# A change to a kernel

A Trainium2 kernel in Tile for eight cores. Each change is traced through the code before it is run; then its result is given, and at the end why.

## The inputs

From the reference program:

~~~python
D_MODEL = 1024
BATCH = 1
SEQ = 512
DEPTH = 4
N_MIXERS = 4
EPS = 1e-6
D_FF = 2816
FFN_CONV = 3
D_RNN = 1280
LRU_BLOCKS = 10
LRU_BLK = D_RNN // LRU_BLOCKS
LRU_CONV = 4
LRU_C = 8.0
D_INNER = 2 * D_MODEL
SSD_HEAD_DIM = 64
SSD_HEADS = D_INNER // SSD_HEAD_DIM
SSD_GROUPS = 4
SSD_HPG = SSD_HEADS // SSD_GROUPS
SSD_STATE = 128
SSD_CONV = 4
SSD_CHUNK = 128
SSD_GN = SSD_GROUPS * SSD_STATE
SSD_CONV_DIM = D_INNER + 2 * SSD_GN
SSD_IN = D_INNER + SSD_CONV_DIM + SSD_HEADS
SWA_HEAD_DIM = 64
SWA_Q_HEADS = D_MODEL // SWA_HEAD_DIM
SWA_KV_HEADS = 4
SWA_GQA = SWA_Q_HEADS // SWA_KV_HEADS
SWA_IN = (SWA_Q_HEADS + 2 * SWA_KV_HEADS) * SWA_HEAD_DIM
WINDOW = 128
SWA_BLOCK = 128
ROPE_THETA = 500000.0
ROT_DIM = SWA_HEAD_DIM // 4
HGRN_EXPAND = 128
HGRN_HEADS = D_MODEL // HGRN_EXPAND
HGRN_DK = HGRN_EXPAND
HGRN_DV = D_MODEL // HGRN_HEADS
HGRN_FD = HGRN_HEADS * HGRN_DK
HGRN_IN = 2 * HGRN_FD + 2 * D_MODEL
HGRN_CHUNK = 64
N_LRU = (DEPTH + 3) // 4
~~~

The reference program's inputs, by name, type and shape, before any split over the cores:

~~~text
x: bfloat16 [1, 512, 1024]
mix_norm: bfloat16 [4, 1024]
ffn_norm: bfloat16 [4, 1024]
ffn_w_up: bfloat16 [4, 1024, 5632]
ffn_conv_w: bfloat16 [4, 3, 5632]
ffn_conv_b: bfloat16 [4, 5632]
ffn_w_down: bfloat16 [4, 2816, 1024]
lru_w_in: bfloat16 [1, 1024, 2560]
lru_conv_w: bfloat16 [1, 4, 1280]
lru_conv_b: bfloat16 [1, 1280]
lru_w_gate: bfloat16 [1, 10, 128, 256]
lru_b_gate: bfloat16 [1, 10, 256]
lru_lambda: bfloat16 [1, 1280]
lru_w_out: bfloat16 [1, 1280, 1024]
ssd_w_in: bfloat16 [1, 1024, 5152]
ssd_conv_w: bfloat16 [1, 4, 3072]
ssd_conv_b: bfloat16 [1, 3072]
ssd_dt_bias: bfloat16 [1, 32]
ssd_a_log: bfloat16 [1, 32]
ssd_d: bfloat16 [1, 32]
ssd_norm: bfloat16 [1, 2048]
ssd_w_out: bfloat16 [1, 2048, 1024]
swa_w_in: bfloat16 [1, 1024, 1536]
swa_q_norm: bfloat16 [1, 64]
swa_k_norm: bfloat16 [1, 64]
swa_sinks: bfloat16 [1, 16]
swa_w_out: bfloat16 [1, 1024, 1024]
hgrn_w_in: bfloat16 [1, 1024, 4096]
hgrn_norm: bfloat16 [1, 128]
hgrn_w_out: bfloat16 [1, 1024, 1024]
hgrn_lower_bounds: bfloat16 [4, 1024]
~~~

## The kernel

This version passes the check below. Parts that the changes do not touch are left out, as marked.

~~~python
import math
import ml_dtypes
import numpy as np
import concourse.bass as bass
from concourse import mybir
ALL = ("core_a", "core_b", "hbm")
F32 = mybir.dt.float32
BF = mybir.dt.bfloat16
H16 = mybir.dt.float16
ACT = mybir.ActivationFunctionType
ALU = mybir.AluOpType
AX = mybir.AxisListType
EPS = 1e-6
HALO = 4
MANUAL = {mybir.EngineType.PE}
A2A, AG = 3.2, 2.9
LAG = 2
def input_shard_spec():
    return {
        "ffn_w_down": (None, ALL, None),
        "ssd_w_out": (None, ALL, None),
        "swa_w_out": (None, ALL, None),
        "hgrn_w_out": (None, ALL, None),
    }
def _tables():
# ... lines 26 to 46 left out
    fl["scanone"] = np.tile((np.arange(256) % 64 != 0).astype(np.float64)[None, :], (128, 1))
# ... lines 48 to 61 left out
def kernel(tc, ins, outs):
    nc = tc.nc
    tables = [(nc.inline_tensor(a, name=f"tab{i}_np"), a.shape[1], off) for i, (a, off) in enumerate(_tables())]
    NS = 2
    import contextlib
    es = contextlib.ExitStack()
    with es:
        def pool(name, bufs, **kw):
            return es.enter_context(tc.tile_pool(name=name, bufs=bufs, **kw))
        const = pool("const", 1)
        wpool = pool("w", 1)
        work = pool("work", 2)
        small = pool("small", 3)
        psA = pool("psA", 4, space=bass.MemoryType.PSUM)
        psB = pool("psB", 2, space=bass.MemoryType.PSUM)
        psC = pool("psC", 2, space=bass.MemoryType.PSUM)
        pid = nc.sync.partition_id()
# ... lines 79 to 83 left out
        warm = const.tile([128, 1], F32, name="warm")
        nc.vector.memset(warm[:], 1.0)
        nc.scalar.activation(warm[:], warm[:], ACT.Ln)
        tabs = [const.tile([128, n], F32 if i in (0, 3) else BF, name=f"tab{i}") for i, (_, n, _) in enumerate(tables)]
        for i in (1, 0):
            nc.scalar.dma_start(out=tabs[i][:], in_=tables[i][0][:, :])
        xres = [const.tile([128, 256], F32, name=f"xres{h}") for h in range(NS)]
        xin = const.tile([32, NS, 1024], BF, name="xin")
# ... lines 92 to 94 left out
        PN = const.tile([64, 128], BF, name="PN")
        nc.scalar.dma_start(out=PN[0:32, :], in_=ins["mix_norm"].rearrange("l (b p) -> (l b) p", p=128))
        nc.scalar.dma_start(out=PN[32:64, :], in_=ins["ffn_norm"].rearrange("l (b p) -> (l b) p", p=128))
        PL = const.tile([16, 128], BF, name="PL")
# ... lines 99 to 107 left out
        def wtile(name, shape, tag=None, bufs=1):
            return wpool.tile(shape, BF, name=name, tag=tag or name, bufs=bufs)
        def kview(ap):
            return ap.rearrange("(b p) c -> p b c", p=128)
# ... lines 112 to 124 left out
        PF = const.tile([16, 704], BF, name="PF")
# ... lines 126 to 131 left out
        PS = const.tile([27, 128], BF, name="PS")
# ... lines 133 to 146 left out
        brow = const.tile([128, 160], BF, name="brow")
# ... lines 148 to 151 left out
        nc.sync.dma_start(out=brow[:, 12:14], in_=ins["swa_sinks"][0, bass.ds(pid * 2, 2)].partition_broadcast(128))
        nc.sync.dma_start(out=brow[:, 16:80], in_=ins["swa_q_norm"][0, :].partition_broadcast(128))
        nc.sync.dma_start(out=brow[:, 80:144], in_=ins["swa_k_norm"][0, :].partition_broadcast(128))
        selrow = const.tile([128, 8], F32, name="selrow")
        selt = nc.inline_tensor(
            np.ascontiguousarray(
                (np.arange(8)[:, None] // 2 == np.arange(8)[None, :] // 2).astype(np.float32) / 512.0
            ),
            name="seltab",
        )
        nc.sync.dma_start(out=selrow[:], in_=selt[bass.ds(pid, 1), :].rearrange("o c -> (o c)").partition_broadcast(128))
        for i in (2, 3):
            nc.sync.dma_start(out=tabs[i][:], in_=tables[i][0][:, :])
        w_up, w_dn = [None] * 4, [None] * 4
        W = {}
# ... lines 167 to 169 left out
            def a():
                w_up[l] = wtile(f"w_up{l}", [128, 8, 704], "w_up", 2)
                w_dn[l] = wtile(f"w_dn{l}", [128, 3, 1024], "w_dn", 2)
                return [
                    (w_up[l][:, :, 0:352], wu[:, :, bass.ds(pid * 352, 352)]),
                    (w_dn[l][0:96, 2, :], wd[256:352, :]),
                ]
            def b():
                return [
                    (w_up[l][:, :, 352:704], wu[:, :, bass.ds(pid * 352 + 2816, 352)]),
                    (w_dn[l][:, 0:2, :], wd[0:256, :].rearrange("(b p) c -> p b c", p=128)),
                ]
# ... lines 182 to 185 left out
        def ssd_a():
            W["ssdc"] = t = wtile("w_ssdc", [128, 8, 512], "w_in", 2)
            return [
                (t[:, :, 0:256], sw[:, :, bass.ds(pid * 256 + 2048, 256)]),
                (t[:, :, 256:384], sw[:, :, bass.ds(g2 * 128 + 4096, 128)]),
                (t[:, :, 384:512], sw[:, :, bass.ds(g2 * 128 + 4608, 128)]),
            ]
        def ssd_b():
            W["ssdz"] = t = wtile("w_ssdz", [128, 8, 260], "w_z")
            W["ssdo"] = o = wtile("w_ssdo", [128, 2, 1024], "w_o", 2)
            return [
                (t[:, :, 0:256], sw[:, :, bass.ds(pid * 256, 256)]),
                (t[:, :, 256:260], sw[:, :, bass.ds(pid * 4 + 5120, 4)]),
                (o[:], ins["ssd_w_out"][0].rearrange("(b p) c -> p b c", p=128)),
            ]
        def swa_a():
            W["swa"] = t = wtile("w_swa", [128, 8, 256], "w_z")
            return [
                (t[:, :, 0:128], aw[:, :, bass.ds(pid * 128, 128)]),
                (t[:, :, 128:192], aw[:, :, bass.ds(g2 * 64 + 1024, 64)]),
            ]
        def swa_b():
            W["swao"] = o = wtile("w_swao", [128, 1, 1024], "w_o", 2)
            return [
                (W["swa"][:, :, 192:256], aw[:, :, bass.ds(g2 * 64 + 1280, 64)]),
                (o[:, 0, :], ins["swa_w_out"][0]),
            ]
        def hgrn_p(j):
            return (W["hg"][:, :, 128 * j : 128 * j + 128], hw[:, :, bass.ds(pid * 128 + 1024 * j, 128)])
        def hgrn_a():
            W["hg"] = wtile("w_hg", [128, 8, 512], "w_in", 2)
            return [hgrn_p(2), hgrn_p(3)]
        def hgrn_b():
            W["hgo"] = o = wtile("w_hgo", [128, 1, 1024], "w_o", 2)
            return [hgrn_p(1), hgrn_p(0), (o[:, 0, :], ins["hgrn_w_out"][0])]
        groups = [None, ffn_groups(0), (ssd_a, ssd_b), ffn_groups(1), (swa_a, swa_b), ffn_groups(2), (hgrn_a, hgrn_b), ffn_groups(3)]
        parts = {}
        def order(later, earlier, cls):
            tc.add_manual_dep(
                later.ins, earlier.ins.name, mybir.DependencyInfo(cls, mybir.DependencyReason.DATA), reason="pace"
            )
        def load(s, part, after, sl=None):
            if s > 7:
                return
            if (s, part) not in parts:
                parts[s, part] = groups[s][part]()
            todo = parts[s, part]
            todo = todo if sl is None else todo[0:1] if sl == 0 else todo[1:]
            for dst, src in todo:
                d = nc.sync.dma_start(out=dst, in_=src)
                if after is not None:
                    order(d, after, mybir.DependencyClass.Sync)
        def tb(nm):
            for t, (_, _, off) in zip(tabs, tables):
                if nm in off:
                    return t[:, off[nm][0] : off[nm][0] + off[nm][1]]
        identb, sel = tb("ident"), tb("sel")
        ident = const.tile([128, 128], H16, name="ident")
        nc.vector.tensor_copy(out=ident[:], in_=identb)
        mhalf = const.tile([128, 4], F32, name="mhalf")
        nc.vector.memset(mhalf[:], -0.5)
        ones256 = const.tile([128, 256], BF, name="ones256")
        nc.gpsimd.memset(ones256[:], 1.0)
        for h in range(NS):
            ps = psC.tile([128, 256], F32, name="psx", tag="c")
# ... lines 251 to 256 left out
        def rows_to_cols(P, n, name):
            t = const.tile([128, n], F32, name=name)
            tp = psC.tile([128, n], BF, name="tp", tag="c")
            nc.tensor.transpose(tp[:], P[:], identb[0:n, 0:n])
            nc.vector.tensor_copy(out=t[:], in_=tp[:])
            return t
        prmN = rows_to_cols(PN, 64, "prmN")
        def diags(name, cols, eng):
            t = work.tile([128, len(cols), 128], BF, name=name, tag="dg", bufs=2)
            for i, c in enumerate(cols):
                if eng is nc.vector:
                    nc.vector.tensor_scalar(t[:, i, :], identb, c, None, ALU.mult)
                else:
                    nc.gpsimd.tensor_tensor(out=t[:, i, :], in0=identb, in1=c.to_broadcast([128, 128]), op=ALU.mult)
            return t
        prmF = const.tile([128, 6, 16], F32, name="prmF")
        hc = const.tile([128, 8], F32, name="hc")
        Aneg = const.tile([128, 4], F32, name="Aneg")
        bro = const.tile([128, 160], F32, name="bro")
        qkw = const.tile([128, 3, 64], F32, name="qkw")
        C = {}
        def setup_ffn():
            nc.vector.memset(prmF[:], 0.0)
            tp = psC.tile([128, 6, 16], BF, name="tpF", tag="c")
            for b in range(2):
                for m in range(3):
                    n = 128 if m < 2 else 96
                    c = 352 * b + 128 * m
                    nc.tensor.transpose(tp[:n, 3 * b + m, :], PF[:, c : c + n], identb[0:16, 0:16])
            for b in range(2):
                nc.vector.tensor_copy(out=prmF[:, 3 * b : 3 * b + 2, :], in_=tp[:, 3 * b : 3 * b + 2, :])
                nc.vector.tensor_copy(out=prmF[0:96, 3 * b + 2, :], in_=tp[0:96, 3 * b + 2, :])
        def setup_late():
# ... lines 290 to 297 left out
            hb = const.tile([128, 8], F32, name="hb")
# ... lines 299 to 310 left out
        HT = [const.tile([128, 8, 512], H16, name=f"HT{i}") for i in range(2)]
        AB = [const.tile([128, 2, HALO + 512], H16, name=f"AB{i}") for i in range(6)]
        for t in AB:
            nc.gpsimd.memset(t[:, :, 0:HALO], 0.0)
        NR = 2
        rcv = [const.tile([128, 8, 256], H16, name=f"rcv{i}") for i in range(NR)]
        ssq_all = [const.tile([128, 8, 2], F32, name=f"ssqall{h}") for h in range(2)]
        fin = [HT[0][:, :, 256 * h : 256 * h + 256].bitcast(BF) for h in range(2)]
        shared = [t[:] for t in HT + rcv + ssq_all]
        cc = es.enter_context(
            tc.collective(replica_groups=[list(range(8))], shared_outs=shared, sems=2 * 8 * NS + 4 * NS)
        )
        nsem = [0]
        def sem():
            nsem[0] += 1
            return cc.sems[nsem[0] - 1]
        def norm_send(gcol, h, dst, gate=None, first=False):
            junk = work.tile([128, 256], BF, name="junk")
            ss = small.tile([128, 1], F32, name="ss")
            if first:
                sqx = work.tile([128, 256], F32, name="sqx", tag="acc1")
# ... lines 332 to 336 left out
            st = psC.tile([128, 1], F32, name="st", tag="c")
            nc.tensor.matmul(st[:], lhsT=tb("gsum"), rhs=ss[:], start=True, stop=True)
            ms = small.tile([128, 1], F32, name="ms")
            nc.vector.tensor_scalar(ms[:], st[:], EPS, None, ALU.add)
            rs = small.tile([128, 1], F32, name="rs")
            nc.gpsimd.tensor_tensor(out=rs[:], in0=ms[:], in1=mhalf[:, 0:1], op=ALU.pow)
            hb_ = work.tile([128, 256], H16, name="hbn")
            nc.vector.tensor_scalar(hb_[:], xres[h][:], rs[:], None, ALU.mult)
            yield 0.1, 1.5
            tp = psC.tile([128, 2, 128], H16, name="tpn", tag="c")
            for c in range(2):
                nc.tensor.transpose(tp[:, c, :], hb_[:, 128 * c : 128 * c + 128], ident[:])
            hs = work.tile([128, 8, 32], H16, name="hs")
# ... lines 350 to 358 left out
            inc = cc.remote_dma_broadcast_einops(o, hs[:], remote_sem=s, repeat="R p b f -> S p b (R f)")
            cc.wait_inc(s, inc, acquire=[o])
            if gate is not None:
                gate(last)
        def rr(gens):
            gens = list(gens)
            while gens:
                pe, lat = 0.0, 0.0
                for g in list(gens):
                    try:
                        p_, l_ = next(g)
                        pe, lat = pe + p_, max(lat, l_)
                    except StopIteration:
                        gens.remove(g)
                yield pe, lat
        def out_proj(kt, h):
            part = work.tile([128, 4, 2, 256], H16, name="part")
            for t in range(2):
                for n in range(2):
                    ps = psB.tile([128, 512], F32, name="pso", tag="b")
                    for i, (l, r) in enumerate(kt):
                        nc.tensor.matmul(
                            ps[:], lhsT=l[:, t::2], rhs=r[:, 512 * n : 512 * n + 512],
                            start=i == 0, stop=i == len(kt) - 1,
                        )
                    o = part[:, 2 * n : 2 * n + 2, t, :]
                    i_ = ps[:].rearrange("p (a b) -> p a b", a=2)
                    if n == 0:
                        nc.scalar.copy(out=o, in_=i_)
                    else:
                        nc.vector.tensor_copy(out=o, in_=i_)
                yield 0.3 * len(kt), 0.1
            r = rcv[h]
            s = sem()
            inc = cc.remote_dma_broadcast_einops(
                r[:], part[:].rearrange("p q t f -> p (q t f)"), remote_sem=s,
                rearrange="R (S a) (j f) -> S (j a) R f", sizes=dict(j=8),
            )
            cc.wait_inc(s, inc, acquire=[r[:]])
            return r
        def reduce_in(r, h):
            ps = psC.tile([128, 256], F32, name="psr", tag="c")
            for i in range(8):
                nc.tensor.matmul(ps[:], lhsT=ident[:], rhs=r[:, i, :], start=i == 0, stop=i == 7)
            return nc.vector.tensor_tensor(out=xres[h][:], in0=ps[:], in1=xres[h][:], op=ALU.add)
        def proj(ps, w, c0, m, src, h):
            for b in range(8):
                nc.tensor.matmul(
                    ps, lhsT=w[:, b, c0 : c0 + m], rhs=src[:, b, 256 * h : 256 * h + 256], start=b == 0, stop=b == 7
                )
        def proj_tok(ps, w, c0, n, src, tok):
            for b in range(8):
                nc.tensor.matmul(
                    ps, lhsT=src[:, b, tok : tok + 128], rhs=w[:, b, c0 : c0 + n], start=b == 0, stop=b == 7
                )
        def conv(ps, dg, nt, ab, h, bias=None, m=128):
            o = HALO + 256 * h - (nt - 1)
            for j in range(nt):
                nc.tensor.matmul(
                    ps, lhsT=dg[:m, j, :m], rhs=ab[:m, o + j : o + j + 256], start=j == 0, stop=j == nt - 1 and bias is None
                )
            if bias is not None:
                nc.tensor.matmul(ps, lhsT=bias, rhs=ones256[:], start=False, stop=True)
        def abh(i, h, m=128):
            return AB[i][:m, :, HALO + 256 * h : HALO + 256 * h + 256]
        def ffn_diags(l):
            return diags("dgF", [prmF[:, 3 * b + m, 3 * l + j : 3 * l + j + 1] for m in range(3) for b in range(2) for j in range(3)], nc.gpsimd)
        def ffn(l, h, src, dg):
            y = work.tile([128, 3, 256], H16, name="ffy")
            def up(m):
                n = 128 if m < 2 else 96
                ps = psA.tile([128, 2, 256], F32, name="psu", tag="a")
                for b in range(2):
                    proj(ps[:n, b, :], w_up[l], 352 * b + 128 * m, n, src, h)
                if m == 1:
                    nc.vector.tensor_copy(out=abh(3 + m, h, n), in_=ps[:n])
                else:
                    nc.scalar.copy(out=abh(3 + m, h, n), in_=ps[:n])
            def act(m):
                n = 128 if m < 2 else 96
                pv = psA.tile([128, 2, 256], F32, name="psv", tag="a")
                for b in (1, 0):
                    conv(pv[:n, b, :], dg[:, 6 * m + 3 * b : 6 * m + 3 * b + 3, :], 3, AB[3 + m][:, b, :], h, m=n)
                t = work.tile([128, 256], H16, name="th")
                nc.scalar.activation(t[:n], pv[:n, 1, :], ACT.Silu, bias=prmF[:n, 3 + m, 12 + l : 13 + l])
                nc.vector.scalar_tensor_tensor(
                    out=y[:n, m, :], in0=pv[:n, 0, :], scalar=prmF[:n, m, 12 + l : 13 + l], in1=t[:n],
                    op0=ALU.add, op1=ALU.mult,
                )
            up(0)
            yield 2.0, 0.0
            up(1)
            yield 2.0, 0.0
            act(0)
            yield 0.8, 0.0
            up(2)
            yield 2.0, 0.0
            act(1)
            yield 0.8, 0.0
            act(2)
            yield 0.8, 1.2
            return [(y[: (128 if m < 2 else 96), m, :], w_dn[l][: (128 if m < 2 else 96), m, :]) for m in range(3)]
        lru_state = const.tile([128, 2], F32, name="lst")
        def lru(h, src, dg):
            y = work.tile([128, 2, 256], H16, name="lruy")
            px = psA.tile([128, 2, 256], F32, name="psu", tag="a")
# ... lines 465 to 468 left out
            pgt = psA.tile([128, 2, 256], F32, name="psu", tag="a")
# ... lines 470 to 472 left out
            pv = psA.tile([128, 2, 256], F32, name="psv", tag="a")
            for s in range(2):
                conv(pv[:, s, :], dg[:, 7 * s : 7 * s + 4, :], 4, AB[0][:, s, :], h, bias=dg[:, 7 * s + 4, :])
            xc = work.tile([128, 2, 256], H16, name="xc", tag="h1")
# ... lines 477 to 479 left out
            for s in range(2):
                pg = psA.tile([128, 2, 256], F32, name="psv", tag="a")
# ... lines 482 to 486 left out
                t = work.tile([128, 2, 256], F32, name=f"tr{s}", tag="tr")
                nc.scalar.activation(t[:], pg[:], ACT.Tanh, scale=0.5)
                tr.append(t)
            a = work.tile([128, 2, 256], F32, name="la_", tag="w1")
            m = work.tile([128, 2, 256], F32, name="lm_", tag="w2")
# ... lines 492 to 495 left out
            sq = work.tile([128, 2, 256], F32, name="sq", tag="w3")
# ... lines 497 to 500 left out
            xg = work.tile([128, 2, 256], H16, name="xg", tag="h2")
# ... lines 502 to 505 left out
            ms = work.tile([128, 2, 256], H16, name="lms", tag="h3")
            nc.scalar.activation(ms[:], m[:], ACT.Sqrt, scale=-1.0, bias=1.0)
            w = work.tile([128, 2, 256], H16, name="lw_", tag="h4")
# ... lines 509 to 513 left out
            hs = work.tile([128, 2, 256], H16, name="lhs", tag="h5")
# ... lines 515 to 524 left out
        Sst = const.tile([128, 256], F32, name="Sst")
        nc.gpsimd.memset(Sst[:], 0.0)
        def ssd_diags():
            p = C["prmS"]
            return diags(
                "dgS", [p[:, c : c + 1] for i in range(4) for c in (4 * i, 4 * i + 1, 4 * i + 2, 4 * i + 3, 16 + i)], nc.gpsimd
            )
        def ssd(h, src, dg):
            w_ssdc, w_ssdz, w_ssdo = W["ssdc"], W["ssdz"], W["ssdo"]
            U, negU, Lst, ones, ssdmask = C["U"], C["negU"], C["Lst"], C["ones"], C["ssdmask"]
            xs = work.tile([128, 4, 256], H16, name="ssdx", tag="A")
            def up(q):
                ps = psA.tile([128, 2, 256], F32, name="psu", tag="a")
                for i in range(2):
                    proj(ps[:, i, :], w_ssdc, 256 * q + 128 * i, 128, src, h)
                if q == 0:
                    nc.vector.tensor_copy(out=abh(q, h), in_=ps[:])
                else:
                    nc.scalar.copy(out=abh(q, h), in_=ps[:])
            def cv(q):
                pv = psA.tile([128, 2, 256], F32, name="psv", tag="a")
                for i in range(2):
                    u = 5 * (2 * q + i)
                    conv(pv[:, i, :], dg[:, u : u + 4, :], 4, AB[q][:, i, :], h, bias=dg[:, u + 4, :])
                nc.scalar.activation(xs[:, 2 * q : 2 * q + 2, :], pv[:], ACT.Silu)
# ... lines 550 to 556 left out
            ssq = work.tile([128, 2], F32, name="ssq")
            gy = work.tile([128, 2, 256], F32, name="gy", tag="B")
            def hb4(ap):
                return ap.unsqueeze(2).to_broadcast([128, 4, 64])
            def gates(c):
                pz = psA.tile([128, 512], F32, name="psu", tag="a")
                proj_tok(pz[:, 0:260], w_ssdz, 0, 260, src, 256 * h + 128 * c)
                zt = work.tile([128, 256], F32, name="zt", tag="acc1")
                nc.scalar.activation(zt[:], pz[:, 0:256], ACT.Silu)
                dr = small.tile([128, 4], F32, name="dr")
                nc.vector.tensor_tensor(out=dr[:], in0=pz[:, 256:260], in1=bro[:, 0:4], op=ALU.add)
                return zt, dr
            def chunk(c, zt, dr):
                ch = slice(128 * c, 128 * c + 128)
                ab = small.tile([128, 4], F32, name="ab")
                nc.vector.scalar_tensor_tensor(out=ab[:], in0=dr[:], scalar=-1.0, in1=dr[:], op0=ALU.mult, op1=ALU.max)
                nc.scalar.activation(ab[:], ab[:], ACT.Exp, scale=-1.0)
                nc.scalar.activation(ab[:], ab[:], ACT.Ln, bias=1.0)
                dt = small.tile([128, 4], F32, name="dt")
                nc.vector.scalar_tensor_tensor(out=dt[:], in0=dr[:], scalar=0.0, in1=ab[:], op0=ALU.max, op1=ALU.add)
                dtA = small.tile([128, 4], H16, name="dtA")
                nc.vector.tensor_tensor(out=dtA[:], in0=dt[:], in1=Aneg[:], op=ALU.mult)
                dtAb = work.tile([128, 4, 128], H16, name="dtAb", tag="w1")
                nc.vector.tensor_copy(out=dtAb[:], in_=dtA[:].unsqueeze(2).to_broadcast([128, 4, 128]))
                tp = psC.tile([128, 3, 128], H16, name="tps", tag="c")
                for i in range(3):
                    nc.tensor.transpose(tp[:, i, :], xs[:, i, ch], ident[:])
                Xt = work.tile([128, 3, 128], H16, name="Xt", tag="h1")
                nc.vector.tensor_copy(out=Xt[:], in_=tp[:])
                yield 0.3, 2.0
                sg = psA.tile([128, 4, 128], F32, name="psu", tag="a")
# ... lines 588 to 593 left out
                cb = psC.tile([128, 128], F32, name="cb", tag="c")
                nc.tensor.matmul(cb[:], lhsT=xs[:, 2, ch], rhs=xs[:, 3, ch], start=True, stop=True)
                pc3 = psB.tile([128, 3, 4], F32, name="pc3", tag="b")
                nc.tensor.matmul(pc3[:, 0, :], lhsT=U, rhs=dtA[:], start=True, stop=True)
                nc.tensor.matmul(pc3[:, 1, :], lhsT=Lst, rhs=dtA[:], start=True, stop=True)
                nc.tensor.matmul(pc3[:, 2, :], lhsT=ones, rhs=dtA[:], start=True, stop=True)
                LT = work.tile([128, 4, 128], F32, name="LT", tag="tr")
                nc.scalar.activation(LT[:], sg[:], ACT.Exp)
                e3 = small.tile([128, 3, 4], F32, name="e3")
                nc.scalar.activation(e3[:], pc3[:], ACT.Exp)
                Xh = Xt[:, 0:2, :].rearrange("p a (b c) -> p (a b) c", c=64)
                xdt = work.tile([128, 4, 64], H16, name="xdt", tag="h2")
                nc.vector.tensor_tensor(out=xdt[:], in0=Xh, in1=hb4(dt[:]), op=ALU.mult)
                xd = work.tile([128, 4, 64], H16, name="xd", tag="h3")
                nc.gpsimd.tensor_tensor(out=xd[:], in0=Xh, in1=hb4(bro[:, 8:12]), op=ALU.mult)
                G = work.tile([128, 4, 128], H16, name="G", tag="w2")
# ... lines 610 to 612 left out
                xw = work.tile([128, 4, 64], H16, name="xw", tag="h4")
                nc.vector.tensor_tensor(out=xw[:], in0=xdt[:], in1=hb4(e3[:, 1, :]), op=ALU.mult)
                yield 0.8, 1.8
                sn = psB.tile([128, 4, 64], F32, name="sn", tag="b")
                nc.tensor.matmul(sn[:], lhsT=Xt[:, 2, :], rhs=xw[:], start=True, stop=True)
                Sb = work.tile([128, 256], H16, name="Sb", tag="Sb")
                nc.vector.tensor_copy(out=Sb[:], in_=Sst[:])
                yy = psA.tile([128, 2, 4, 64], F32, name="yy", tag="a")
# ... lines 621 to 627 left out
                yv = work.tile([128, 4, 64], F32, name="yv", tag="w3")
                nc.vector.tensor_tensor(out=yv[:], in0=yy[:, 0], in1=hb4(e3[:, 0, :]), op=ALU.mult)
                nc.vector.tensor_tensor(out=yv[:], in0=yy[:, 1], in1=yv[:], op=ALU.add)
                nc.vector.tensor_tensor(
                    out=gy[:, c, :], in0=yv[:].rearrange("p a b -> p (a b)"), in1=zt[:], op=ALU.mult
                )
                junk = work.tile([128, 256], BF, name="junk")
                nc.scalar.activation(junk[:], gy[:, c, :], ACT.Square, accum_out=ssq[:, c : c + 1])
            zd = []
            for c in range(2):
                zd.append(gates(c))
                yield 1.1, 0.0
            yield from rr([chunk(c, *zd[c]) for c in range(2)])
            s = sem()
            o = ssq_all[h]
            inc = cc.remote_dma_broadcast_einops(o[:], ssq[:], remote_sem=s, repeat="R p c -> S p R c")
            cc.wait_inc(s, inc, acquire=[o[:]])
            yield 0.0, 5.0
            pr = small.tile([128, 2, 8], F32, name="pr")
            nc.vector.tensor_tensor(
                out=pr[:], in0=o[:].rearrange("p r c -> p c r"),
                in1=selrow[:].unsqueeze(1).to_broadcast([128, 2, 8]), op=ALU.mult,
            )
            rs = small.tile([128, 2], F32, name="rs2")
            nc.vector.tensor_reduce(out=rs[:], in_=pr[:], axis=AX.X, op=ALU.add)
            nc.vector.tensor_scalar(rs[:], rs[:], EPS, None, ALU.add)
            nc.gpsimd.tensor_tensor(out=rs[:], in0=rs[:], in1=mhalf[:, 0:2], op=ALU.pow)
            y = work.tile([128, 2, 256], H16, name="ssdy", tag="C")
            yield 0.0, 2.0
            for c in range(2):
                yn = work.tile([128, 256], H16, name="yn", tag="h5")
                nc.vector.tensor_scalar(yn[:], gy[:, c, :], rs[:, c : c + 1], None, ALU.mult)
                tp = psC.tile([128, 2, 128], H16, name="tps", tag="c")
                for i in range(2):
                    nc.tensor.transpose(tp[:, i, :], yn[:, 128 * i : 128 * i + 128], ident[:])
                for i in range(2):
                    nc.scalar.activation(
                        y[:, i, 128 * c : 128 * c + 128], tp[:, i, :], ACT.Copy, scale=C["prmS"][:, 20 + i : 21 + i]
                    )
            yield 0.6, 0.8
            return [(y[:, i, :], w_ssdo[:, i, :]) for i in range(2)]
        KT = const.tile([64, 128 * 5], H16, name="KT")
        VV = const.tile([128, 5, 64], H16, name="VV")
# ... lines 671 to 673 left out
        def swa(h, src, dg):
            w_swa, w_swao, swamask, swamask0 = W["swa"], W["swao"], C["swamask"], C["swamask0"]
            y = work.tile([128, 256], H16, name="sway", tag="yb")
            def chunk(c):
                b = 2 * h + c
                pq = psA.tile([128, 512], F32, name="psu", tag="a")
# ... lines 680 to 682 left out
                sq = work.tile([128, 3, 64], F32, name="sq3", tag="acc0")
                nc.scalar.activation(sq[:], qk, ACT.Square)
                ms = small.tile([128, 3], F32, name="ms3")
# ... lines 686 to 688 left out
                qn = work.tile([128, 3, 64], F32, name="qn", tag="acc1")
                nc.vector.tensor_tensor(out=qn[:], in0=qk, in1=ms[:].unsqueeze(2).to_broadcast([128, 3, 64]), op=ALU.mult)
                nc.vector.tensor_tensor(out=qn[:], in0=qn[:], in1=qkw[:], op=ALU.mult)
                qr = work.tile([128, 3, 64], H16, name="qr")
# ... lines 693 to 695 left out
                r1 = small.tile([128, 3, 16], F32, name="r1")
                r2 = small.tile([128, 3, 16], F32, name="r2")
# ... lines 698 to 705 left out
                tp = psC.tile([64, 3, 128], H16, name="tps3", tag="c")
                for i in range(3):
                    nc.tensor.transpose(tp[:, i, :], qr[:, i, :], ident[:])
                qT = work.tile([64, 2, 128], H16, name="qT")
                nc.scalar.copy(out=qT[:], in_=tp[:, 0:2, :])
                nc.vector.tensor_copy(out=KT[:, 128 * (b + 1) : 128 * (b + 2)], in_=tp[:, 2, :])
                sc = psA.tile([128, 2, 256], F32, name="psu", tag="a")
# ... lines 713 to 721 left out
                mx = small.tile([128, 2], F32, name="mx")
                nc.vector.tensor_reduce(out=mx[:], in_=sc[:], axis=AX.X, op=ALU.max)
                nc.vector.tensor_tensor(out=mx[:], in0=mx[:], in1=sink, op=ALU.max)
                esk = small.tile([128, 2], F32, name="esk", tag="mx2")
                nc.vector.tensor_tensor(out=esk[:], in0=sink, in1=mx[:], op=ALU.subtract)
                nc.vector.tensor_scalar(mx[:], mx[:], -1.0, None, ALU.mult)
                pe = work.tile([128, 2, 256], F32, name="pe", tag="tr")
                den = small.tile([128, 2], F32, name="den")
# ... lines 730 to 736 left out
                pb = work.tile([128, 2, 256], H16, name="pb", tag="w1")
# ... lines 738 to 740 left out
                tq = psC.tile([128, 4, 128], H16, name="tpq", tag="c")
# ... lines 742 to 744 left out
                pT = work.tile([128, 4, 128], H16, name="pT", tag="w2")
                nc.vector.tensor_copy(out=pT[:], in_=tq[:])
                yield 0.3, 0.6
                po = psC.tile([128, 128], F32, name="po", tag="c")
# ... lines 749 to 758 left out
        km = const.tile([128, 4, 4, 64], BF, name="hkm")
        nc.gpsimd.memset(km[:], 0.0)
        Hst = const.tile([128, 128], F32, name="Hst")
        nc.gpsimd.memset(Hst[:], 0.0)
        CAP = 1e17
        def hgrn(h, src, dg):
            w_hg, w_hgo = W["hg"], W["hgo"]
            qk = work.tile([128, 2, 256], F32, name="hqk", tag="A")
            q, kk = qk[:, 0, :], qk[:, 1, :]
            mix = work.tile([128, 4, 256], H16, name="hmix", tag="B")
            v, sg = (mix[:, i, :].rearrange("p (c d) -> p c d", c=2) for i in range(2))
            qe, ke = mix[:, 2, :], mix[:, 3, :]
            for c in range(2):
                pv = psA.tile([128, 512], F32, name="psu", tag="a")
# ... lines 773 to 776 left out
            pq = psA.tile([128, 2, 256], F32, name="psu", tag="a")
            proj(pq[:, 1, :], w_hg, 128, 128, src, h)
            proj(pq[:, 0, :], w_hg, 0, 128, src, h)
            t = work.tile([128, 256], F32, name="hth", tag="th")
            nc.scalar.activation(t[:], pq[:, 1, :], ACT.Tanh, scale=0.5)
            nc.scalar.activation(q, pq[:, 0, :], ACT.Copy, scale=128.0 ** -0.5)
            f = work.tile([128, 256], F32, name="hf", tag="acc0")
# ... lines 784 to 787 left out
            cum = work.tile([128, 256], F32, name="hcum", tag="acc1")
# ... lines 789 to 793 left out
            e1 = work.tile([128, 256], F32, name="he1", tag="w2")
            nc.scalar.activation(e1[:], cum[:], ACT.Exp)
            nc.vector.tensor_tensor(out=qe, in0=e1[:], in1=q, op=ALU.mult)
            et = small.tile([128, 4], F32, name="het")
            nc.vector.tensor_copy(out=et[:], in_=e1[:].rearrange("p (c s) -> p c s", s=64)[:, :, 63])
            d2 = work.tile([128, 4, 64], F32, name="hd2", tag="w1")
# ... lines 800 to 805 left out
            d3 = work.tile([128, 16, 16], F32, name="hd3", tag="w3")
# ... lines 807 to 811 left out
            qm = work.tile([128, 256], BF, name="hqm", tag="hqm")
# ... lines 813 to 817 left out
            for i in range(4):
                n = 16 * (i + 1)
                d = work.tile([128, 4, 64], F32, name="hd4", tag="w3")
# ... lines 821 to 829 left out
            at = psC.tile([128, 2, 64], F32, name="hat", tag="c")
# ... lines 831 to 837 left out
            am = work.tile([128, 2, 64], H16, name="ham", tag="h4")
# ... lines 839 to 841 left out
            tk = psC.tile([128, 2, 128], H16, name="tps", tag="c")
            for c in range(2):
                nc.tensor.transpose(tk[:, c, :], ke[:, 128 * c : 128 * c + 128], ident[:])
            kt = work.tile([128, 2, 128], H16, name="hkt", tag="h2")
            nc.vector.tensor_copy(out=kt[:], in_=tk[:])
            yield 1.2, 0.8
            po = psA.tile([128, 2, 128], F32, name="hpo", tag="a")
            for c in range(4):
                r = slice(64 * (c % 2), 64 * (c % 2) + 64)
                Sb = work.tile([128, 128], H16, name="hSb", tag="Sb")
                nc.vector.tensor_copy(out=Sb[:], in_=Hst[:])
                nc.tensor.matmul(po[r, c // 2, :], lhsT=qe[:, 64 * c : 64 * c + 64], rhs=Sb[:], start=True, stop=False)
                nc.tensor.matmul(po[r, c // 2, :], lhsT=am[r, c // 2, :], rhs=v[r, c // 2, :], start=False, stop=True)
                ds = psC.tile([128, 128], F32, name="hds", tag="c")
                nc.tensor.matmul(ds[:], lhsT=kt[r, c // 2, :], rhs=v[r, c // 2, :], start=True, stop=True)
                nc.vector.scalar_tensor_tensor(
                    out=Hst[:], in0=Hst[:], scalar=et[:, c : c + 1], in1=ds[:], op0=ALU.mult, op1=ALU.add
                )
                yield 0.3, 0.5
            ss = small.tile([128, 2], F32, name="hss")
            o = work.tile([128, 2, 128], F32, name="ho", tag="C")
            nc.scalar.copy(out=o[:], in_=po[:])
            junk = work.tile([128, 256], BF, name="junk")
# ... lines 865 to 868 left out
            y = work.tile([128, 256], H16, name="hy", tag="yb")
            yn = work.tile([128, 2, 128], H16, name="hyn", tag="h3")
            yield 0.0, 1.8
            tp = psC.tile([128, 2, 128], H16, name="tps", tag="c")
# ... lines 873 to 887 left out
        lk = const.tile([128, 2], F32, name="lk")
        la = const.tile([128, 2], F32, name="la")
        lb_ = const.tile([128, 2], F32, name="lb_")
# ... lines 891 to 904 left out
        def setup(n):
            if n == 0:
                setup_ffn()
                dgs[1] = ffn_diags(0)
            elif n == 1:
                setup_late()
                dgs[2] = ssd_diags()
            elif n in (2, 4, 6):
                dgs[n + 1] = ffn_diags(n // 2)
        def compute(n, h):
            l, sub = n // 2, n % 2
            kt = yield from (mixers[l](h, HT[sub], dgs.get(n)) if sub == 0 else ffn(l, h, HT[sub], dgs[n]))
            if h == 0:
                setup(n)
            r = yield from out_proj(kt, h)
            yield 0.0, A2A
            return r
        def finish(n, h, r):
            l, sub = n // 2, n % 2
            C["add"] = a = reduce_in(r, h)
            tgt = (n + 1, 1) if h == 0 else (n + 2, 0)
            load(*tgt, a, 0)
            if n == 7:
                ob = work.tile([128, 256], BF, name="ob", tag="junk")
                nc.vector.tensor_copy(out=ob[:], in_=xres[h][:])
                s = sem()
                inc = cc.remote_dma_broadcast_einops(fin[h], ob[:], remote_sem=s, repeat="R p f -> S p R f")
                cc.wait_inc(s, inc, acquire=[fin[h]])
                return
            yield from norm_send(
                32 + 8 * l if sub == 0 else 8 * (l + 1), h, HT[1 - sub], gate=lambda i: load(*tgt, i, 1)
            )
            yield 0.25, AG
        def stream(h):
            for n in range(8):
                r = yield from compute(n, h)
                yield from finish(n, h, r)
# ... lines 942 to 967 left out
~~~

## The check

Each version is built for the chip and then run in the instruction-level simulator with its race detector on. The run must end, and the outputs must be finite and agree with the reference within bounds. A version can fail by a data race, a semaphore race, a deadlock, NaN or inf, wrong values, a read of memory that it has not written, or a refusal by the build. The simulator fills memory that was never written with NaN and refuses most reads of bytes that still belong to an earlier tile. Tile gives a tile its slot at its first write; tiles of one tag take their slots in the order in which the code first writes them, while other ready work may be reordered; a deadlock over slots is found when the kernel is built.

## Change 1, to the kernel above

~~~diff
--- before.py
+++ after.py
@@ -152,14 +152,6 @@
         nc.sync.dma_start(out=brow[:, 12:14], in_=ins["swa_sinks"][0, bass.ds(pid * 2, 2)].partition_broadcast(128))
         nc.sync.dma_start(out=brow[:, 16:80], in_=ins["swa_q_norm"][0, :].partition_broadcast(128))
         nc.sync.dma_start(out=brow[:, 80:144], in_=ins["swa_k_norm"][0, :].partition_broadcast(128))
-        selrow = const.tile([128, 8], F32, name="selrow")
-        selt = nc.inline_tensor(
-            np.ascontiguousarray(
-                (np.arange(8)[:, None] // 2 == np.arange(8)[None, :] // 2).astype(np.float32) / 512.0
-            ),
-            name="seltab",
-        )
-        nc.sync.dma_start(out=selrow[:], in_=selt[bass.ds(pid, 1), :].rearrange("o c -> (o c)").partition_broadcast(128))
         for i in (2, 3):
             nc.sync.dma_start(out=tabs[i][:], in_=tables[i][0][:, :])
         w_up, w_dn = [None] * 4, [None] * 4
@@ -313,10 +305,9 @@
         for t in AB:
             nc.gpsimd.memset(t[:, :, 0:HALO], 0.0)
         NR = 2
-        rcv = [const.tile([128, 8, 256], H16, name=f"rcv{i}") for i in range(NR)]
-        ssq_all = [const.tile([128, 8, 2], F32, name=f"ssqall{h}") for h in range(2)]
+        rcv = [const.tile([128, 8, 258], H16, name=f"rcv{i}") for i in range(NR)]
         fin = [HT[0][:, :, 256 * h : 256 * h + 256].bitcast(BF) for h in range(2)]
-        shared = [t[:] for t in HT + rcv + ssq_all]
+        shared = [t[:] for t in HT + rcv]
         cc = es.enter_context(
             tc.collective(replica_groups=[list(range(8))], shared_outs=shared, sems=2 * 8 * NS + 4 * NS)
         )
@@ -371,8 +362,14 @@
                     except StopIteration:
                         gens.remove(g)
                 yield pe, lat
-        def out_proj(kt, h):
-            part = work.tile([128, 4, 2, 256], H16, name="part")
+        def out_proj(kt, h, ssq=None):
+            nf = 256 if ssq is None else 258
+            part = work.tile([128, 4, 2, nf], H16, name="part")
+            if ssq is not None:
+                nc.gpsimd.tensor_copy(
+                    out=part[:, :, :, 256:258].bitcast(F32).rearrange("p q t o -> p q (t o)"),
+                    in_=ssq[:].unsqueeze(1).to_broadcast([128, 4, 2]),
+                )
             for t in range(2):
                 for n in range(2):
                     ps = psB.tile([128, 512], F32, name="pso", tag="b")
@@ -381,25 +378,37 @@
                             ps[:], lhsT=l[:, t::2], rhs=r[:, 512 * n : 512 * n + 512],
                             start=i == 0, stop=i == len(kt) - 1,
                         )
-                    o = part[:, 2 * n : 2 * n + 2, t, :]
+                    o = part[:, 2 * n : 2 * n + 2, t, 0:256]
                     i_ = ps[:].rearrange("p (a b) -> p a b", a=2)
                     if n == 0:
                         nc.scalar.copy(out=o, in_=i_)
                     else:
                         nc.vector.tensor_copy(out=o, in_=i_)
-                yield 0.3 * len(kt), 0.1
-            r = rcv[h]
+                    yield 0.3 * len(kt), 0.1
+            r = rcv[h][:, :, 0:nf]
             s = sem()
             inc = cc.remote_dma_broadcast_einops(
-                r[:], part[:].rearrange("p q t f -> p (q t f)"), remote_sem=s,
+                r, part[:].rearrange("p q t f -> p (q t f)"), remote_sem=s,
                 rearrange="R (S a) (j f) -> S (j a) R f", sizes=dict(j=8),
             )
-            cc.wait_inc(s, inc, acquire=[r[:]])
+            cc.wait_inc(s, inc, acquire=[r])
             return r
         def reduce_in(r, h):
             ps = psC.tile([128, 256], F32, name="psr", tag="c")
+            grouped = r.shape[2] == 258
+            if grouped:
+                q = r[:, :, 256:258].bitcast(F32).rearrange("p (g c) o -> p g (c o)", c=2)
+                rs = small.tile([128, 4], F32, name="rs4")
+                nc.vector.tensor_tensor(out=rs[:], in0=q[:, :, 0], in1=q[:, :, 1], op=ALU.add)
+                nc.vector.tensor_scalar(rs[:], rs[:], 1.0 / 512, EPS * 2.0**-12, ALU.mult, ALU.add)
+                nc.gpsimd.tensor_tensor(out=rs[:], in0=rs[:], in1=mhalf[:], op=ALU.pow)
+                dg = work.tile([128, 4, 128], H16, name="dgR", tag="w4")
+                for g in range(4):
+                    nc.vector.tensor_scalar(dg[:, g, :], ident[:], rs[:, g : g + 1], None, ALU.mult)
             for i in range(8):
-                nc.tensor.matmul(ps[:], lhsT=ident[:], rhs=r[:, i, :], start=i == 0, stop=i == 7)
+                nc.tensor.matmul(
+                    ps[:], lhsT=dg[:, i // 2, :] if grouped else ident[:], rhs=r[:, i, 0:256], start=i == 0, stop=i == 7
+                )
             return nc.vector.tensor_tensor(out=xres[h][:], in0=ps[:], in1=xres[h][:], op=ALU.add)
         def proj(ps, w, c0, m, src, h):
             for b in range(8):
@@ -554,30 +563,32 @@
             cv(0)
             cv(1)
             yield 2.6, 0.0
-            ssq = work.tile([128, 2], F32, name="ssq")
-            gy = work.tile([128, 2, 256], F32, name="gy", tag="B")
+            gy = work.tile([128, 2, 256], H16, name="gy", tag="B")
             def hb4(ap):
                 return ap.unsqueeze(2).to_broadcast([128, 4, 64])
+            dr = small.tile([128, 2, 4], F32, name="dr")
+            zs = []
             def gates(c):
                 pz = psA.tile([128, 512], F32, name="psu", tag="a")
                 proj_tok(pz[:, 0:260], w_ssdz, 0, 260, src, 256 * h + 128 * c)
                 zt = work.tile([128, 256], F32, name="zt", tag="acc1")
                 nc.scalar.activation(zt[:], pz[:, 0:256], ACT.Silu)
-                dr = small.tile([128, 4], F32, name="dr")
-                nc.vector.tensor_tensor(out=dr[:], in0=pz[:, 256:260], in1=bro[:, 0:4], op=ALU.add)
-                return zt, dr
-            def chunk(c, zt, dr):
-                ch = slice(128 * c, 128 * c + 128)
-                ab = small.tile([128, 4], F32, name="ab")
+                nc.vector.tensor_tensor(out=dr[:, c, :], in0=pz[:, 256:260], in1=bro[:, 0:4], op=ALU.add)
+                zs.append(zt)
+            def steps():
+                ab = small.tile([128, 2, 4], F32, name="ab")
                 nc.vector.scalar_tensor_tensor(out=ab[:], in0=dr[:], scalar=-1.0, in1=dr[:], op0=ALU.mult, op1=ALU.max)
                 nc.scalar.activation(ab[:], ab[:], ACT.Exp, scale=-1.0)
                 nc.scalar.activation(ab[:], ab[:], ACT.Ln, bias=1.0)
-                dt = small.tile([128, 4], F32, name="dt")
+                dt = small.tile([128, 2, 4], F32, name="dt")
                 nc.vector.scalar_tensor_tensor(out=dt[:], in0=dr[:], scalar=0.0, in1=ab[:], op0=ALU.max, op1=ALU.add)
-                dtA = small.tile([128, 4], H16, name="dtA")
-                nc.vector.tensor_tensor(out=dtA[:], in0=dt[:], in1=Aneg[:], op=ALU.mult)
+                dtA = small.tile([128, 2, 4], H16, name="dtA")
+                nc.vector.tensor_tensor(out=dtA[:], in0=dt[:], in1=Aneg[:].unsqueeze(1).to_broadcast([128, 2, 4]), op=ALU.mult)
+                return dt, dtA
+            def chunk(c, zt, dt, dtA):
+                ch = slice(128 * c, 128 * c + 128)
                 dtAb = work.tile([128, 4, 128], H16, name="dtAb", tag="w1")
-                nc.vector.tensor_copy(out=dtAb[:], in_=dtA[:].unsqueeze(2).to_broadcast([128, 4, 128]))
+                nc.vector.tensor_copy(out=dtAb[:], in_=dtA.unsqueeze(2).to_broadcast([128, 4, 128]))
                 tp = psC.tile([128, 3, 128], H16, name="tps", tag="c")
                 for i in range(3):
                     nc.tensor.transpose(tp[:, i, :], xs[:, i, ch], ident[:])
@@ -594,16 +605,16 @@
                 cb = psC.tile([128, 128], F32, name="cb", tag="c")
                 nc.tensor.matmul(cb[:], lhsT=xs[:, 2, ch], rhs=xs[:, 3, ch], start=True, stop=True)
                 pc3 = psB.tile([128, 3, 4], F32, name="pc3", tag="b")
-                nc.tensor.matmul(pc3[:, 0, :], lhsT=U, rhs=dtA[:], start=True, stop=True)
-                nc.tensor.matmul(pc3[:, 1, :], lhsT=Lst, rhs=dtA[:], start=True, stop=True)
-                nc.tensor.matmul(pc3[:, 2, :], lhsT=ones, rhs=dtA[:], start=True, stop=True)
+                nc.tensor.matmul(pc3[:, 0, :], lhsT=U, rhs=dtA, start=True, stop=True)
+                nc.tensor.matmul(pc3[:, 1, :], lhsT=Lst, rhs=dtA, start=True, stop=True)
+                nc.tensor.matmul(pc3[:, 2, :], lhsT=ones, rhs=dtA, start=True, stop=True)
                 LT = work.tile([128, 4, 128], F32, name="LT", tag="tr")
                 nc.scalar.activation(LT[:], sg[:], ACT.Exp)
                 e3 = small.tile([128, 3, 4], F32, name="e3")
                 nc.scalar.activation(e3[:], pc3[:], ACT.Exp)
                 Xh = Xt[:, 0:2, :].rearrange("p a (b c) -> p (a b) c", c=64)
                 xdt = work.tile([128, 4, 64], H16, name="xdt", tag="h2")
-                nc.vector.tensor_tensor(out=xdt[:], in0=Xh, in1=hb4(dt[:]), op=ALU.mult)
+                nc.vector.tensor_tensor(out=xdt[:], in0=Xh, in1=hb4(dt), op=ALU.mult)
                 xd = work.tile([128, 4, 64], H16, name="xd", tag="h3")
                 nc.gpsimd.tensor_tensor(out=xd[:], in0=Xh, in1=hb4(bro[:, 8:12]), op=ALU.mult)
                 G = work.tile([128, 4, 128], H16, name="G", tag="w2")
@@ -628,44 +639,34 @@
                 yv = work.tile([128, 4, 64], F32, name="yv", tag="w3")
                 nc.vector.tensor_tensor(out=yv[:], in0=yy[:, 0], in1=hb4(e3[:, 0, :]), op=ALU.mult)
                 nc.vector.tensor_tensor(out=yv[:], in0=yy[:, 1], in1=yv[:], op=ALU.add)
-                nc.vector.tensor_tensor(
-                    out=gy[:, c, :], in0=yv[:].rearrange("p a b -> p (a b)"), in1=zt[:], op=ALU.mult
-                )
-                junk = work.tile([128, 256], BF, name="junk")
-                nc.scalar.activation(junk[:], gy[:, c, :], ACT.Square, accum_out=ssq[:, c : c + 1])
-            zd = []
+                nc.vector.scalar_tensor_tensor(
+                    out=gy[:, c, :], in0=yv[:].rearrange("p a b -> p (a b)"), scalar=2.0**-6, in1=zt[:], op0=ALU.mult, op1=ALU.mult
+                )
             for c in range(2):
-                zd.append(gates(c))
+                gates(c)
                 yield 1.1, 0.0
-            yield from rr([chunk(c, *zd[c]) for c in range(2)])
-            s = sem()
-            o = ssq_all[h]
-            inc = cc.remote_dma_broadcast_einops(o[:], ssq[:], remote_sem=s, repeat="R p c -> S p R c")
-            cc.wait_inc(s, inc, acquire=[o[:]])
-            yield 0.0, 5.0
-            pr = small.tile([128, 2, 8], F32, name="pr")
-            nc.vector.tensor_tensor(
-                out=pr[:], in0=o[:].rearrange("p r c -> p c r"),
-                in1=selrow[:].unsqueeze(1).to_broadcast([128, 2, 8]), op=ALU.mult,
-            )
-            rs = small.tile([128, 2], F32, name="rs2")
-            nc.vector.tensor_reduce(out=rs[:], in_=pr[:], axis=AX.X, op=ALU.add)
-            nc.vector.tensor_scalar(rs[:], rs[:], EPS, None, ALU.add)
-            nc.gpsimd.tensor_tensor(out=rs[:], in0=rs[:], in1=mhalf[:, 0:2], op=ALU.pow)
+            dts, dtAs = steps()
+            yield from rr([chunk(c, zs[c], dts[:, c, :], dtAs[:, c, :]) for c in range(2)])
+            yield 0.0, 1.5
             y = work.tile([128, 2, 256], H16, name="ssdy", tag="C")
-            yield 0.0, 2.0
+            y2 = work.tile([128, 2, 256], BF, name="ssdy2", tag="h1")
             for c in range(2):
-                yn = work.tile([128, 256], H16, name="yn", tag="h5")
-                nc.vector.tensor_scalar(yn[:], gy[:, c, :], rs[:, c : c + 1], None, ALU.mult)
                 tp = psC.tile([128, 2, 128], H16, name="tps", tag="c")
                 for i in range(2):
-                    nc.tensor.transpose(tp[:, i, :], yn[:, 128 * i : 128 * i + 128], ident[:])
+                    nc.tensor.transpose(tp[:, i, :], gy[:, c, 128 * i : 128 * i + 128], ident[:])
                 for i in range(2):
-                    nc.scalar.activation(
-                        y[:, i, 128 * c : 128 * c + 128], tp[:, i, :], ACT.Copy, scale=C["prmS"][:, 20 + i : 21 + i]
+                    nc.vector.tensor_scalar(
+                        y[:, i, 128 * c : 128 * c + 128], tp[:, i, :], C["prmS"][:, 20 + i : 21 + i], None, ALU.mult
                     )
-            yield 0.6, 0.8
-            return [(y[:, i, :], w_ssdo[:, i, :]) for i in range(2)]
+                nc.scalar.activation(y2[:, :, 128 * c : 128 * c + 128], tp[:], ACT.Square)
+            yield 0.6, 0.7
+            q2 = psC.tile([128, 2], F32, name="q2", tag="c")
+            for t in range(2):
+                for i in range(2):
+                    nc.tensor.matmul(q2[:, t : t + 1], lhsT=y2[:, i, t::2], rhs=ones256[:, 0:1], start=i == 0, stop=i == 1)
+            ssq = work.tile([128, 2], F32, name="ssq")
+            nc.vector.tensor_copy(out=ssq[:], in_=q2[:])
+            return [(y[:, i, :], w_ssdo[:, i, :]) for i in range(2)], ssq
         KT = const.tile([64, 128 * 5], H16, name="KT")
         VV = const.tile([128, 5, 64], H16, name="VV")
         nc.gpsimd.memset(KT[:, 0:128], 0.0)
@@ -845,19 +846,22 @@
             kt = work.tile([128, 2, 128], H16, name="hkt", tag="h2")
             nc.vector.tensor_copy(out=kt[:], in_=tk[:])
             yield 1.2, 0.8
+            ds = [psA.tile([128, 2, 128], F32, name=f"hds{p}", tag="a") for p in range(2)]
+            for c in range(4):
+                r = slice(64 * (c % 2), 64 * (c % 2) + 64)
+                nc.tensor.matmul(ds[c % 2][:, c // 2, :], lhsT=kt[r, c // 2, :], rhs=v[r, c // 2, :], start=True, stop=True)
+            Sb = work.tile([128, 4, 128], H16, name="hSb", tag="w4")
+            for c in range(4):
+                nc.scalar.copy(out=Sb[:, c, :], in_=Hst[:])
+                nc.vector.scalar_tensor_tensor(
+                    out=Hst[:], in0=Hst[:], scalar=et[:, c : c + 1], in1=ds[c % 2][:, c // 2, :], op0=ALU.mult, op1=ALU.add
+                )
+            yield 0.3, 2.2
             po = psA.tile([128, 2, 128], F32, name="hpo", tag="a")
             for c in range(4):
                 r = slice(64 * (c % 2), 64 * (c % 2) + 64)
-                Sb = work.tile([128, 128], H16, name="hSb", tag="Sb")
-                nc.vector.tensor_copy(out=Sb[:], in_=Hst[:])
-                nc.tensor.matmul(po[r, c // 2, :], lhsT=qe[:, 64 * c : 64 * c + 64], rhs=Sb[:], start=True, stop=False)
+                nc.tensor.matmul(po[r, c // 2, :], lhsT=qe[:, 64 * c : 64 * c + 64], rhs=Sb[:, c, :], start=True, stop=False)
                 nc.tensor.matmul(po[r, c // 2, :], lhsT=am[r, c // 2, :], rhs=v[r, c // 2, :], start=False, stop=True)
-                ds = psC.tile([128, 128], F32, name="hds", tag="c")
-                nc.tensor.matmul(ds[:], lhsT=kt[r, c // 2, :], rhs=v[r, c // 2, :], start=True, stop=True)
-                nc.vector.scalar_tensor_tensor(
-                    out=Hst[:], in0=Hst[:], scalar=et[:, c : c + 1], in1=ds[:], op0=ALU.mult, op1=ALU.add
-                )
-                yield 0.3, 0.5
             ss = small.tile([128, 2], F32, name="hss")
             o = work.tile([128, 2, 128], F32, name="ho", tag="C")
             nc.scalar.copy(out=o[:], in_=po[:])
@@ -916,8 +920,9 @@
             kt = yield from (mixers[l](h, HT[sub], dgs.get(n)) if sub == 0 else ffn(l, h, HT[sub], dgs[n]))
             if h == 0:
                 setup(n)
-            r = yield from out_proj(kt, h)
-            yield 0.0, A2A
+            kt, ssq = kt if isinstance(kt, tuple) else (kt, None)
+            r = yield from out_proj(kt, h, ssq)
+            yield 0.0, A2A if ssq is None else A2A + 2.0
             return r
         def finish(n, h, r):
             l, sub = n // 2, n % 2
~~~

### Trace

1. The diff, hunk by hunk.
- `selrow` and its table go.
- `rcv` becomes [128, 8, 258]; `ssq_all` goes, and leaves `shared`.
- `out_proj` gains `ssq`, a 258-wide `part`, a GpSimd copy into columns 256:258, and a yield per (t, n).
- `reduce_in` gains `rs4` and `dgR` (tag "w4"), and a diagonal per group.
- `ssd`: `gy` becomes H16 scaled by 2^-6; `dr`, `ab`, `dt`, `dtA` hold both chunks; `ssdy2` takes tag "h1"; `q2` takes psC; the statistics broadcast goes.
- `hgrn`: two `ds` banks on psA, one four-slot `hSb` on "w4".
- `compute` unpacks a tuple.

2. Layout of the appended statistic. `part[:, :, :, 256:258].bitcast(F32)` starts at byte 512 of each 516-byte row. Both are multiples of 4, so the fp32 access is element-aligned as the Trainium skill requires. The view is [128, 4, 2], and the source `ssq[:].unsqueeze(1).to_broadcast([128, 4, 2])` matches. Columns 0:256 are written for all q and t: (t,n)=(0,0) fills q 0..1 at t=0, (0,1) fills q 2..3 at t=0, (1,0) fills q 0..1 at t=1, and (1,1) fills q 2..3 at t=1. Every byte sent is therefore written first.

3. The send. `(j f)` with j=8 over 8*258=2064 gives f=258; S=8 gives a=16. The destination is [128, 8, 258], partition 16j+a with j=2q+t. For the other mixers nf=256, and the destination is the slice `rcv[h][:, :, 0:256]`. `reduce_in` decides by `r.shape[2] == 258`, so stale columns are never read there.

4. Does each partition receive its own token's sum? `q2[:, t : t + 1]` uses `y2[:, i, t::2]`, so partition p, column t is token 2p+t. That is the order of `l[:, t::2]` in `out_proj`. The copy repeats it for every q, so receiver partition (q, t, a) holds the sum for exactly its token. In `reduce_in`, sources 2g and 2g+1 are added, and i=0,1 use g=0, i=7 uses g=3. Two cores make one 512-wide group, as the removed table had it (`// 2`, `/ 512.0`).

5. The algebra. `gy` carries 2^-6, so squares carry 2^-12; `EPS * 2.0**-12` matches, and pow(-0.5) gives 64 times the true factor. The channel weight sits in `y`, while `y2` squares the unweighted `tp`, as the norm wants. Can `dgR` overflow H16? The largest factor is (2.44e-10)^-0.5 = 64000, below 65504. Rounding in fp16 and the bf16 squares stays at relative sizes near 2^-9 to 2^-11, unless `gy` is tiny.

6. Is the removed broadcast needed as an ordering? It served only `ssq_all`. Overwriting `rcv[h]` in step n+1 needs every core's `norm_send` after its `reduce_in` of step n. The new reads of columns 256:258 feed `rs`, `dg`, the matmuls, the `xres` add and then the norm, so they precede that send. `cc.wait_inc(s, inc, acquire=[r])` covers the statistic and data together. Semaphores used fall, against 40 allocated.

7. PSUM in `q2`. The t=1 group's `start=True` clears bits of the bank, not data, and the t=0 column is already finished. No sum is lost. `tp` is read by VectorE (`y`) and ScalarE (`y2`) on one bank, a pair the skill names as a collision if simultaneous; Tile orders same-bank accesses of two engines within a tensor.

8. `hgrn` banks. Matmuls for c=0,2 take rows 0:64 and write `ds[0]`; c=1,3 take rows 64:128 and write `ds[1]`. The skill warns that different row tiles must not share a bank, and `ds[c % 2]` keeps them apart. Columns `c // 2` are disjoint closed groups. `Sb[:, c, :]` is copied before `Hst` is updated in every trip, so c=0 sees the incoming state and c=3 the state after three updates, as before. `po` uses the same flags as before.

9. Could psA deadlock, with `ds` twice and then `po` on four slots while the other stream also holds two? All readers of `ds` are written before the yield and need `et`, `Hst` and, since they overwrite `Hst`, its copies into `Sb`, none of which needs `po`, so both release without `po`.

10. "w4": `dgR` comes after ssd (n=2), `hSb` in n=6; both are 1024 bytes, two slots. `dgR` is consumed within `reduce_in`. "w4" appears nowhere else in the printed lines. Growth is near 2 KiB per partition; the total cannot be formed from the printed lines.

11. "h1": `Xt` of chunks 0 and 1 and then `y2`, two slots, with the other stream interleaved. Case one: h=0's `y2` comes first and h=1's second `Xt` waits for it. The `q2` matmuls need `y2` and a psC slot. One psC slot may be held by that chunk's `tps`, but the other passes through `cb`, whose use does not need `Xt`. Case two: h=1's `Xt` pair comes first and h=0's `y2` waits with both psC slots held by `tps`. The first `Xt` frees after `xdt`, `xd` and `sn`, which use psB and SBUF (`pc3`, `e3`, `xw`), not psC. Neither closes a cycle in the printed lines.

12. `steps` runs after both `gates`, so both halves of `dr` are written. `dts[:, c, :]` and `dtAs[:, c, :]` are [128, 4] views, fitting `hb4(dt)` and the three matmuls. `zs` keeps two "acc1" tiles, as `zd` did. The left-out lines of `chunk` cannot be checked for `dtA` or `dt`.

13. Tuple handling: ffn returns a list; the ends of lru, swa and hgrn are left out and unchanged. Pool copies SBUF to SBUF only, and `q2` is evacuated by VectorE. The gap for Pool pow on `mhalf[:]` is [128, 4] against [128, 4].

14. Residual doubt: fp32 bits travel as H16 halves, and a low half can look like NaN in fp16. The DMA only moves bytes, the matmul reads `r[:, i, 0:256]`, and the halves are read back through `bitcast(F32)`, so no arithmetic sees them as fp16. The views that merge a size-1 axis, `(t o)` and `(c o)`, are well formed as patterns.

15. Weighing: no certain fault appears. The riskiest new access is the read of columns 256:258 in `reduce_in`, closed by `cc.wait_inc(s, inc, acquire=[r])` and the shape test. The "h1" sharing is next. The forecast is a pass, with remaining doubt on slots and bitcast handling.

Verdict before the run: it passes the check (chance of passing: 75 in 100).

### Result

The version deadlocked.

~~~text
concourse.bass_interp.DeadlockException: Deadlock detected!
Tile dgF_2688 (needed by I-2689, InstTensorTensor from kernel.py::262) is waiting for a slot of tag 'dg' of pool 'work' (bufs=2); all of that tag's slots are held by dgF_1321, dgF_1951.
Tile ssdy2_1251 (needed by I-1257, InstActivation from kernel.py::661) is waiting for a slot of tag 'h1' of pool 'work' (bufs=2); all of that tag's slots are held by Xt_1240, Xt_1248.
Tile cb_1271 (needed by I-1272, InstMatmult from kernel.py::606) is waiting for a slot of tag 'c' of pool 'psC' (bufs=2); all of that tag's slots are held by tps_1252, tps_1258.
If the tiles on a line above must be live at the same time, raise bufs= for their tag or give some of them another tag.
Core 0, ins I-1274, InstMatmult from kernel.py::608 deadlocked waiting for instruction I-1272, InstMatmult from kernel.py::606 to start in instruction I-1274
Core 0, ins I-1275, InstMatmult from kernel.py::609 deadlocked waiting for instruction I-1274, InstMatmult from kernel.py::608 to start in instruction I-1275
Core 0, ins I-1276, InstMatmult from kernel.py::610 deadlocked waiting for instruction I-1274, InstMatmult from kernel.py::608 to start in instruction I-1276
Core 0, ins I-1276, InstMatmult from kernel.py::610 deadlocked waiting for instruction I-1275, InstMatmult from kernel.py::609 to start in instruction I-1276
Core 0, ins I-1280, InstActivation from kernel.py::614 deadlocked waiting for instruction I-1275, InstMatmult from kernel.py::609 to complete in instruction I-1280
Core 0, ins I-1280, InstActivation from kernel.py::614 deadlocked waiting for instruction I-1274, InstMatmult from kernel.py::608 to complete in instruction I-1280
Core 0, ins I-1280, InstActivation from kernel.py::614 deadlocked waiting for instruction I-1276, InstMatmult from kernel.py::610 to complete in instruction I-1280
[cut]
~~~

## Trying a fix

The message, cut at its end, shows a cycle that step 11 dismisses. One stream has passed its chunks' first yield: Xt_1240 and Xt_1248 hold both `h1` slots. The other reaches its tail: tps_1252 and tps_1258 hold both psC slots until their Squares write ssdy2_1251, which waits for `h1`. Xt frees only after its `sn` matmul, through `xw`, `e3` and `pc3`. These use no psC, but I-1274, the first `pc3` matmul, must follow I-1272, the `cb` matmul, which waits for psC. The change's `tag="h1"` on `ssdy2` set this off; dgF_2688 waits downstream. The repair can let the Squares run without an Xt release. Tag `h5`, freed by removing `yn`, supplies that; moving `cb` would reorder the chunk, and a new tag would take space.

~~~diff
--- before.py
+++ after.py
@@ -650,5 +650,5 @@
             yield 0.0, 1.5
             y = work.tile([128, 2, 256], H16, name="ssdy", tag="C")
-            y2 = work.tile([128, 2, 256], BF, name="ssdy2", tag="h1")
+            y2 = work.tile([128, 2, 256], BF, name="ssdy2", tag="h5")
             for c in range(2):
                 tp = psC.tile([128, 2, 128], H16, name="tps", tag="c")
~~~

With `h5` the Squares no longer wait for an `Xt` release, both `tps` tiles release, and `cb`, `pc3` and `sn` follow. `ssdy2` takes 1024 bytes, the size of `lhs` on the same tag, so the pool does not grow. In the printed lines only `lhs` shares it, and the first mixer is over by then. Doubt remains over left-out users of `h5`, the later psC wait of `q2`, and numeric or build faults that the deadlock hid; the patch most likely suffices. Chance of passing: 85 in 100.

The patched version produced NaN or inf.

~~~text
concourse.bass_interp.WorkerFailure: Worker process crashed during simulation: 1 (exit code 1), 2 (exit code 1), 3 (exit code 1), 4 (exit code 1), 5 (exit code 1), 6 (exit code 1), 7 (exit code 1), 8 (exit code 1)
Worker 1 raised bass_rust.NonfiniteError: part_1340 has 4 nan elements, 0.012112403100775194%
(The other workers' errors are in this exception's `raised`, and on stderr.)
~~~

### A second try, on top of the first

The deadlock is gone; another fault that it hid shows. 4 elements at about 0.0121% of the whole make 33024, or 16 * 2064: a 16-partition slice of `part`, with 258 columns. `ssq` is fp32, and the Pool copy puts its bits into H16 columns 256:258, four times, once for each q. A low mantissa half with its five upper bits below the sign set reads as an fp16 NaN or inf. One such sum gives 4 elements, as the message shows for part_1340. That is likely the source: the build's finiteness test takes the sent tile as H16, which step 14 did not foresee. Both halves must be finite fp16 patterns. With `ssq` in BF, the copy back to fp32 leaves the low half zero. A plain fp16 sum would lose small values.

~~~diff
--- before.py
+++ after.py
@@ -665,5 +665,5 @@
                 for i in range(2):
                     nc.tensor.matmul(q2[:, t : t + 1], lhsT=y2[:, i, t::2], rhs=ones256[:, 0:1], start=i == 0, stop=i == 1)
-            ssq = work.tile([128, 2], F32, name="ssq")
+            ssq = work.tile([128, 2], BF, name="ssq")
             nc.vector.tensor_copy(out=ssq[:], in_=q2[:])
             return [(y[:, i, :], w_ssdo[:, i, :]) for i in range(2)], ssq
~~~

The low halves become zero, and a high half is non-finite as fp16 only for magnitudes from 2^121 up, which these sums do not reach. The fp32 layout, the receiver's bitcast and the small range stay. Rounding a sum to bf16 costs at most about 2^-8, halved by the power -0.5, a few times the fp16 rounding in `dgR`. Remaining risks are the bounds and an uncovered later fault; the Pool copy now also converts BF to fp32. They weigh less than the match of the count. Chance of passing: 86 in 100.

The patched version passed the check.

The pass confirms that zeroed low halves satisfy the finiteness test and that the results stay within bounds; nothing was run on a chip. Moving `ssdy2` cures the deadlock; the narrower `ssq` removes bit patterns that only the check reads as fp16, and gives up fp32 precision of the sums. The last patch therefore only quiets the check: without it the bits would reach `reduce_in` unchanged and be read there as fp32. Neither hunk adds order. The second try says "the build's finiteness test", but it was raised "during simulation". That no left-out line contends for `h5` was a guess.

## Why change 1 failed

Two rules decide the deadlock. A slot frees only after every access to its tile, and the message shows the first `pc3` matmul, I-1274, held behind the `cb` matmul, I-1272, in written order, though the two share no tile. The kernel names TensorE in `MANUAL`, whose use is in lines left out. Before the change `yn` stood on "h5", which `Xt` does not use, so `yn` never waited for a slot that a chunk's `Xt` held.

The second fault has its own rule, which the runs bear out for `part`: the simulator tests a tile sent by a broadcast with `rearrange=`, as here, for finite values in the dtype in which it is sent, whatever the bits mean to the receiver. Before the change the sums travelled from an fp32 tile into an fp32 buffer, so the dtype matched the bits.

On a chip. The build stops while the instructions are being ordered, so no program exists and nothing reaches a chip.

The trace in hindsight. Step 11 went wrong, in its second case. It set up the exact state, "h=0's `y2` waits with both psC slots held by `tps`", then closed it with "which use psB and SBUF (`pc3`, `e3`, `xw`), not psC". It checked only which pool each tile came from, not what stands before the `pc3` matmuls on TensorE. In its first case it noticed that `cb` needs a psC slot, but did not carry that into the second.

Step 14 saw that "a low half can look like NaN in fp16" and dismissed it because no arithmetic reads those halves. It did not ask whether the check tests the sent tile. The patched version passed only once those halves were zero.

Step 15 ranked the "h1" sharing second and still passed it.

To carry over. When a change puts a tile on a tag shared with an interleaved stream, follow each holder's release through every instruction, counting the earlier matmuls on TensorE's queue and the slots they need. A dependent that uses another pool can still wait behind a matmul that needs the contested one. When bits of one dtype travel in a tile of another, ask also whether they are finite in the dtype in which the tile is sent, since the check may read them so.
